# A change to a kernel

A Trainium2 kernel in raw Bass. Each change is traced through the code before it is run; then its result is given, and at the end why.

## The inputs

From the reference program:

~~~python
D_MODEL = 1024
BATCH = 1
SEQ = 256
DEPTH = 2
N_MIXERS = 2
N_HEADS = 8
HEAD_DIM = D_MODEL // N_HEADS
ATTN_WIDTH = N_HEADS * HEAD_DIM
BLOCK = 256
TOPK_BLOCKS = 3
QUERY_CHUNK = 32
CONV_WIDTH = 3
D_FF = int(math.ceil((8 * D_MODEL / 3) / 256) * 256)
N_ATTN_LAYERS = (DEPTH + 1) // 2
N_CONV_LAYERS = DEPTH // 2
EPS = 1e-6
N_A_LAYERS = DEPTH // 2
N_B_LAYERS = DEPTH - N_A_LAYERS
MIX_W = D_MODEL
MEM_LEN = 256
MEM_HEADS = 4
MEM_HEAD_DIM = 64
MEM_W = MEM_HEADS * MEM_HEAD_DIM
SEQ_MIX_W = MIX_W - MEM_W
HGRN_EXPAND = 128
HGRN_HEADS = SEQ_MIX_W // HGRN_EXPAND
HGRN_DK = HGRN_EXPAND
HGRN_DV = SEQ_MIX_W // HGRN_HEADS
HGRN_CHUNK = 64
SB_HEAD_DIM = 64
SB_HEADS = SEQ_MIX_W // SB_HEAD_DIM
SB_BLOCK = 128
A_IN_W = 4 * SEQ_MIX_W + MEM_W
B_IN_W = SEQ_MIX_W + MEM_W
N_GROUPS = 4
EXPERTS_PER_GROUP = 4
N_EXPERTS = N_GROUPS * EXPERTS_PER_GROUP
TOP_K_IN_GROUP = 2
D_EXPERT = 256
DEEPNORM_ALPHA = (2 * DEPTH) ** 0.25
DEEPNORM_BETA = (8 * DEPTH) ** -0.25
def setup_inputs(seed=0):
    out = dict(first_inputs(seed))
    for name, value in second_inputs(seed + 1).items():
        if name != "x":
            out[name + "_2"] = value
    return out
def setup_inputs(seed=0):
    import zlib
    import numpy as np
    out = dict(_drawn_inputs(seed))
    spreads = {}
    factors = {'norm_mix': 3.464,
     'norm_ffn': 4.515,
     'q_gain': 8.0,
     'k_gain': 8.0,
     'mem_2': 3.461,
     'a_gnorm_2': 8.0,
     'w_mem_kv_2': 2.999,
     'b_group_2': 8.0,
     'b_router_2': 8.0}
    for name, (base, spread) in spreads.items():
        noise = np.random.default_rng([zlib.crc32(name.encode()), seed]).standard_normal(out[name].shape)
        drawn = base * np.exp(spread * noise) if base else spread * noise
        out[name] = __import__('jax').numpy.asarray(drawn.astype(out[name].dtype))
    for name, factor in factors.items():
        out[name] = (out[name] * factor).astype(out[name].dtype)
    return out
~~~

## The kernel

This version passes the check below. Parts that the changes do not touch are left out, as marked.

~~~python
from contextlib import ExitStack, contextmanager
import concourse.bass as bass
from concourse import mybir
F32 = mybir.dt.float32
F32R = mybir.dt.float32r
U8 = mybir.dt.uint8
I32 = mybir.dt.int32
ALU = mybir.AluOpType
ACT = mybir.ActivationFunctionType
AX = mybir.AxisListType
P = 128
S = 256
TT = S // P
D = 1024
KT = D // P
NC = 512
UK = 4
RAW = 6
SPL = 3
DEPTH = 2
HEADS = 8
FF = 2816
FW = 256
NFF = FF // FW
NEXP = 16
GRP = 4
NTILE = NEXP + GRP
MIX = 768
HG = MIX // P
# ... lines 30 to 33 left out
class Count:
    def __init__(self, sem):
        self.sem, self.n, self.per, self.it = sem, 0, 0, None
    def value(self, ahead=0):
        return self.n + ahead if self.it is None else self.it * self.per + (self.n + ahead)
    def up(self, by=1):
        self.n += by
        return self.value()
# ... lines 42 to 67 left out
PLAN = stream_plan()
# ... lines 69 to 71 left out
def build(nc, A, out):
    ctx = ExitStack()
    with ctx:
        def sb(name, shape, dt=F32):
            return ctx.enter_context(nc.sbuf_tensor(name, shape, dt))
        def sem(name):
            return ctx.enter_context(nc.semaphore(name))
        raw = [sb(f"raw{i}", [P, UK, NC]) for i in range(RAW)]
        wh = [sb(f"w_high{i}", [P, UK, NC], F32R) for i in range(SPL)]
        wl = [sb(f"w_low{i}", [P, UK, NC], F32R) for i in range(SPL)]
        xs = sb("x_rows", [P, TT, D])
# ... lines 83 to 88 stand in the diff
        ah = sb("act_high", [P, 2, S], F32R)
        al = sb("act_low", [P, 2, S], F32R)
        ident = sb("ident", [P, P])
        ones = sb("ones", [P, P])
# ... lines 93 to 128 left out
        sel_turned = tv[:, :, :].rearrange("p t d -> p (t d)")[:, 0:1280].rearrange("p (w t s) -> p w t s", w=GRP + 1, t=TT)
# ... lines 130 to 132 left out
        ps = ctx.enter_context(nc.psum_tensor("ps", [P, 8, 512], F32))
        raw_loaded = [sem(f"raw_loaded{i}") for i in range(RAW)]
        cols_loaded = sem("cols_loaded")
        small_loaded = sem("small_loaded")
        masks_loaded = sem("masks_loaded")
        x_loaded = sem("x_loaded")
        ada_first = [sem(f"ada_first{i}") for i in range(6)]
# ... lines 140 to 145 stand in the diff
        act_step = sem("act_step")
        dve_step = sem("dve_step")
        ada_used = sem("ada_used")
        ada_acc = sem("ada_acc")
        sc_ready = sem("sc_ready")
        mod_sums = sem("mod_sums")
        mod_taken = sem("mod_taken")
# ... lines 153 to 157 left out
        xt_ready = sem("xt_ready")
# ... lines 159 to 161 left out
        lin_evac = sem("lin_evac")
# ... lines 163 to 166 left out
        x_ready = sem("x_ready")
# ... lines 168 to 247 left out
        def mem_wave(l, w):
# ... lines 249 to 256 left out
            return dict(heads=heads, w=4 * P, spans=((0, S), (S, 2 * S)),
                        turns=((0, 0), (P, 2 * P), (2 * P, P), (3 * P, 3 * P)), blk=HG + w, nb=1, rows=64,
# ... lines 259 to 303 left out
        def _(sp):
# ... lines 305 to 337 left out
            def gate_up(wg, wu, c0, j):
                g, u = (w.rearrange("(k p) n -> p k n", p=P) for w in (wg, wu))
                for q, k in enumerate((0, UK)):
                    load(g[:, k:k + UK, c0], u[:, k:k + UK, c0],
                         lambda r: r[:, :, 0:FW], lambda r: r[:, :, FW:2 * FW], j + q)
            def down(wd, c0, j):
                d = wd[c0, :].rearrange("(k p) (h n) -> p k h n", p=P, h=2)
                load(d[:, 0, :, :], d[:, 1, :, :], lambda r: r[:, 0:2, :], lambda r: r[:, 2:4, :], j)
            def ffn(chunks, gu, dn):
                gu(0, 0)
                n[0] += 2
                loops, rest = divmod(chunks - 1, 2)
                with looped(sp, loops, {hsp: 6, lsp: 6}) as it:
                    for r in range(2):
                        gu(it * 2 + (r + 1), 3 * r)
                        dn(it * 2 + r, 3 * r + 2)
                n[0] += 6 * loops
                for c in range(2 * loops + 1, chunks):
                    gu(c, 0)
                    dn(c - 1, 2)
                    n[0] += 3
                dn(chunks - 1, 0)
                n[0] += 1
# ... lines 361 to 364 left out
            def moe(layer):
# ... lines 366 to 376 left out
                loops = (NEXP - 1) // 2
# ... lines 378 to 428 left out
            for t in range(TT):
                sp.wait_ge(x_ready, xrd.up())
                sp.dma_start(out.rearrange("b (t p) d -> p (b t) d", p=P)[:, t, :], xs[:, t, :]).then_inc(out_done, 16)
            sp.wait_ge(out_done, 32)
        @block.gpsimd
        def _(pool):
            used = Count(ada_used)
            def ada(layer, c0, c1):
                v = A["w_ada"][layer].rearrange("(k p) n -> p k n", p=P)
                def chunk(c):
                    for q in range(2):
                        pool.wait_ge(ada_used, used.up())
                        pool.dma_start(cring[:, q, :, :], v[:, q * UK:(q + 1) * UK, bass.ds(c * NC, NC)]) \
                            .then_inc(ada_loaded[q], 16)
                if layer == c0 == 0:
                    used.n = 5
                    chunk(4)
                    gate_rows(0)
                    c0 = 5
                with looped(pool, c1 - c0, {used: 2}) as it:
                    chunk(it + c0)
            def gate_rows(layer):
                for g, c0 in enumerate((2 * D, 5 * D)):
                    pool.dma_start(gb[:, g, :], A["b_ada"][layer:layer + 1, c0:c0 + D].to_broadcast([P, D])) \
                        .then_inc(row_loaded, 16)
            xrd = Count(x_ready)
            ada(0, 0, 12)
            ada(1, 0, 8)
# ... lines 457 to 462 stand in the diff
                pool.dma_start(lnv[:, 0, :], A[f"ln_{kind}_g_2"][layer:layer + 1, :].to_broadcast([P, D])) \
                    .then_inc(row_loaded, 16)
                pool.dma_start(lnv[:, 1, :], A[f"ln_{kind}_b_2"][layer:layer + 1, :].to_broadcast([P, D])) \
                    .then_inc(row_loaded, 16)
            def router_rows(layer):
                pool.dma_start(rw[:, :, 0:4], A["w_group_2"][layer].rearrange("(k p) n -> p k n", p=P)) \
                    .then_inc(row_loaded, 16)
                pool.dma_start(rw[:, :, 4:20], A["w_router_2"][layer].rearrange("(k p) n -> p k n", p=P)) \
                    .then_inc(row_loaded, 16)
                pool.dma_start(rbias[:, 0:4], A["b_group_2"][layer:layer + 1, :].to_broadcast([P, 4])) \
# ... lines 473 to 479 stand in the diff
            for dst, src in ((mstrict, "k_strict"), (nstrict, "k_nstrict"), (nones, "k_nones")):
                pool.dma_start(dst, A[src]).then_inc(row_loaded, 16)
            pst, lnd = Count(pool_step), Count(ln_applied)
            def apply_rows(turns):
                pool.wait_ge(x_ready, xrd.up())
                pool.wait_ge(xt_ready, 4 * turns)
                if turns != 8:
                    pool.wait_ge(window_ready, 2 if turns == 7 else GRP + 4)
                pool.wait_ge(row_loaded, ROWS[turns])
                for t in range(TT):
                    pool.tensor_tensor(xs[:, t, :], xs[:, t, :], lnv[:, 0, :], ALU.mult).then_inc(pool_step, 1)
                    pool.wait_ge(pool_step, pst.up())
                    pool.tensor_tensor(xs[:, t, :], xs[:, t, :], lnv[:, 1, :], ALU.add).then_inc(ln_applied if t else pool_step, 1)
# ... lines 493 to 495 left out
            ln_rows("ffn", 0)
# ... lines 497 to 502 left out
        def _(act):
# ... lines 504 to 508 left out
            def split(j=0, waited=False):
# ... lines 510 to 515 left out
                if u >= SPL and not waited:
                    act.wait_ge(unit_used, used.up())
                act.activation(wh[u % SPL][:, :, 0:w], raw[u % RAW][:, :, 0:w], ACT.Copy).then_inc(h_split, 1)
                hsp.up()
            def ahead(upto):
                while n[0] < upto + SPL:
                    split()
                    n[0] += 1
            xt, v, hhr = Count(xt_ready), Count(v_ready), Count(hh_ready)
            rtr, xrd, x0r = Count(root_ready), Count(x_ready), Count(x0_ready)
            evac = Count(lin_evac)
# ... lines 527 to 540 left out
            def ln_rest(scale0=True):
                if scale0:
                    act.wait_ge(stat_ready, stat.up())
                    act.activation(xs[:, 0, :], xs[:, 0, :], ACT.Identity, bias=st[:, 6:7], scale=st[:, 4:5]).then_inc(scaled0, 1)
# ... lines 545 to 548 left out
            def rms_stats(first=False):
                root_table()
                for t in range(TT):
                    if not first:
                        act.wait_ge(x_ready if t else x0_ready, (xrd if t else x0r).up())
                    act.activation(tv[:, t, :], xs[:, t, :], ACT.Square, accum_out=st[:, t:t + 1]).then_inc(act_step, 1)
# ... lines 555 to 558 left out
            def transposed_mod(scale, shift, taken):
                if taken:
                    act.wait_ge(mod_taken, taken)
                for g in range(0, 4, 2):
                    act.wait_ge(xt_ready, xt.up(2))
# ... lines 564 to 568 left out
                    for j in (g, g + 1):
                        act.activation(hh[:, 2 * j:2 * j + 2, :], bank_k(j), ACT.Copy).then_inc(hh_ready, 1)
                        hhr.up()
            def transposed():
                for g in range(4):
                    act.wait_ge(xt_ready, xt.up())
                    act.activation(hh[:, 2 * g:2 * g + 2, :], bank_k(g), ACT.Copy).then_inc(hh_ready, 1)
                    hhr.up()
# ... lines 577 to 587 left out
            def pair(b=0, e=2):
                return ps[:, 2 * (lin[0] % 2) + b:2 * (lin[0] % 2) + e, :]
            def chunk_ready(ph, c):
                ahead(PLAN[ph] + 2 * c + 1)
                act.wait_ge(unit_used, PLAN[ph] + 2 * c + 2)
# ... lines 593 to 605 left out
            def head_out(src, dst):
                act.wait_ge(o_ready, orr.up())
                act.activation(dst, src, ACT.Copy).then_inc(oh_ready, 1)
# ... lines 609 to 622 left out
            def heads(waves, banks, begun=0, between=None, after_exps=None):
                def turn_out(w):
# ... lines 625 to 627 left out
                    act.activation(turned(w, waves[w])[:, :, 0:c], ps[:, o:o + 2, 0:c], ACT.Copy).then_inc(pt_evac, 1)
# ... lines 629 to 641 left out
            for c in range(6):
# ... lines 643 to 646 left out
                if c < 4:
                    act.activation(FT[:, 4 * c:4 * c + 4, :].rearrange("p k t -> p (k t)"),
                                                  pair().rearrange("p a b -> p (a b)"), ACT.Copy).then_inc(act_step, 1)
# ... lines 650 to 652 left out
                    act.activation(sq, pair().rearrange("p a b -> p (a b)"), ACT.Square).then_inc(lin_evac, 1)
                    act.wait_ge(lin_evac, evac.up())
                else:
                    if c == 4:
                        qk_rs()
                    act.activation(tv[:, :, (c - 4) * NC:(c - 3) * NC], pair(), ACT.Copy).then_inc(lin_evac, 1)
                    act.wait_ge(lin_evac, evac.up())
# ... lines 660 to 663 left out
            def wo(ph):
                ahead(PLAN[ph] + 1)
                ahead(PLAN[ph] + 4)
            def norm_first(which, taken):
                rms_stats()
                transposed_mod(*mod(which), taken)
# ... lines 670 to 676 stand in the diff
                    silr.up()
                def high():
                    act.wait_ge(at_ready, atr.up())
                    act.activation(ah[:, :, :], ps[:, 2, :].rearrange("p (k t) -> p k t", k=2), ACT.Copy).then_inc(ah_ready, 1)
                    ahr.up()
                def chunk(j):
                    high()
                    split(j)
                    silu()
                    split(j + 1, True)
                    split(j + 2)
                ahead(PLAN[ph])
                assert n[0] == PLAN[ph] + SPL
                split()
# ... lines 691 to 702 stand in the diff
            ffn("ffn0", NFF)
            ahead(PLAN["win"])
            norm_first(0, 5)
            ptk = Count(lin_taken)
            for c in range(6):
                chunk_ready("win", c)
                if c < 2:
                    i = act.activation(FT[:, 4 * c:4 * c + 4, :].rearrange("p k t -> p (k t)"),
                                       pair().rearrange("p a b -> p (a b)"), ACT.Copy)
                else:
                    i = act.activation(Z[:, 0:1024] if c % 2 == 0 else Z[:, 1024:2048],
                                       pair().rearrange("p a b -> p (a b)"), ACT.Copy)
                i.then_inc(lin_evac, 1)
                act.wait_ge(lin_evac, evac.up())
                lin[0] += 1
                if c in (2, 3, 4, 5):
                    act.wait_ge(lin_taken, ptk.up())
            ahead(PLAN["wout"])
            for g in range(2):
                act.activation(hh[:, 4 * g:4 * g + 4, :], Z[:, 1024 * g:1024 * g + 1024].rearrange("p (k t) -> p k t", k=4), ACT.Copy).then_inc(hh_ready, 1)
# ... lines 723 to 733 stand in the diff
                act.activation(mv[:, l, :, :].rearrange("p b m -> p (b m)"), pair(1, 2).rearrange("p a b -> p (a b)"), ACT.Copy).then_inc(lin_evac, 1)
# ... lines 735 to 741 stand in the diff
                act.wait_ge(lin_evac if last else act_step, (evac if last else step).up())
            def rows(c0, w):
                act.activation(tv[:, :, c0:c0 + w], pair()[:, :, 0:w], ACT.Copy).then_inc(lin_evac, 1)
                act.wait_ge(lin_evac, evac.up())
# ... lines 746 to 787 left out
            def router_high(rows_need):
                act.wait_ge(row_loaded, rows_need)
                act.activation(rwh, rw, ACT.Copy).then_inc(rw_high, 1)
# ... lines 791 to 803 left out
            def outs_high(a):
                act.wait_ge(v_ready, v.up())
                act.activation(two_heads(hh, a), two_heads(sfx, a), ACT.Copy).then_inc(hh_ready, 1)
# ... lines 807 to 823 left out
            act.wait_ge(x_ready, xrd.up())
# ... lines 825 to 829 left out
            def moe(ph, scale, shift):
                def sort_in():
                    act.wait_ge(router_sums, rsum.up())
                    act.activation(rows_h, x_parts, ACT.Copy).then_inc(rows_high, 1)
# ... lines 834 to 846 left out
                def window_in(w, ks=slice(0, KT)):
                    if w >= 2:
                        act.wait_ge(scattered, sct.up())
                    act.activation(window_h(hh, w)[:, ks, :], in_windows[:, w, ks, :], ACT.Copy).then_inc(window_high, 1)
# ... lines 851 to 855 left out
                def high():
                    act.wait_ge(at_ready, atr.up())
                    act.activation(ah[:, :, 0:P], ps[:, 1, 0:S].rearrange("p (k s) -> p k s", k=2), ACT.Copy).then_inc(ah_ready, 1)
                    ahr.up()
                def turns_out():
                    act.wait_ge(sel_turns, stn.up())
                    act.activation(sel_turned[:, 0:4, :, :].rearrange("p w t s -> p (w t s)"),
                                   ps[:, 6:8, :].rearrange("p a c -> p (a c)"), ACT.Copy).then_inc(act_step, 1)
                    act.wait_ge(act_step, step.up())
                    act.activation(sel_turned[:, 4, :, :].rearrange("p t s -> p (t s)"), ps[:, 5, 0:S], ACT.Copy).then_inc(turns_taken, 1)
                    act.wait_ge(turns_taken, ttk.up())
                def over_in():
                    act.wait_ge(over_gathered, ovg.up())
                    act.activation(in_windows[:, GRP, :, :].rearrange("p k s -> p (k s)"),
                                   ps[:, 4:6, :].rearrange("p a c -> p (a c)"), ACT.Copy).then_inc(over_taken, 1)
                    act.wait_ge(over_taken, ovt.up())
                def turn_in(w):
                    act.activation(turn_r(w), sel_turned[:, w, :, :], ACT.Copy).then_inc(turn_high, 1)
                    thi.up()
                def y_part(h):
                    act.activation(window_h(hh, GRP)[:, 4 * h:4 * h + 4, :], ps[:, 2 + h, :].rearrange("p (k s) -> p k s", s=P),
                                   ACT.Copy).then_inc(y_high, 1)
# ... lines 878 to 984 left out
        def _(dve):
# ... lines 986 to 999 left out
            def ahead(upto):
                while n[0] < upto + SPL:
                    split()
                    n[0] += 1
# ... lines 1004 to 1043 left out
            msum, mtk = Count(mod_sums), Count(mod_taken)
# ... lines 1045 to 1075 left out
            def transposed_mod(scale, shift):
                for g in range(0, 4, 2):
                    dve.wait_ge(xt_ready, xt.up())
# ... lines 1079 to 1087 left out
            def transposed_plain():
                for g in range(4):
                    low(g)
                xt.n += 4
# ... lines 1092 to 1121 left out
            def head_low(src, h, dst):
                dve.wait_ge(oh_ready, ohr.up())
                dve.tensor_tensor(dst, src, h.bitcast(F32), ALU.subtract).then_inc(ol_ready, 1)
# ... lines 1125 to 1195 left out
            def add_gated(g, after):
                dve.wait_ge(row0_ready, r0r.up())
                for t in range(TT):
# ... lines 1199 to 1201 left out
                    dve.tensor_tensor(tv[:, t, :].rearrange("p (a n) -> p a n", a=2), y,
                                         gb[:, g, :].rearrange("p (a n) -> p a n", a=2), ALU.mult).then_inc(dve_step, 1)
                    dve.wait_ge(dve_step, step.up())
                    dve.tensor_tensor(xs[:, t, :], xs[:, t, :], tv[:, t, :], ALU.add).then_inc(x_ready if t else x0_ready, 1)
                    dve.wait_ge(x_ready if t else x0_ready, (xrd if t else x0r).up())
                ahead(PLAN[after] - 1)
            ahead(PLAN["wo0"] + 1)
            ahead(PLAN["wo0"] + 2)
            add_gated(0, "ffn0")
            mod_cols(0, 1, 3)
# ... lines 1212 to 1217 stand in the diff
                    for t in range(TT):
                        sil = Z[:, t * FW:(t + 1) * FW]
                        up = ps[:, t, FW:2 * FW]
                        dve.scalar_tensor_tensor(
                            Z[:, 512 + t * FW:512 + (t + 1) * FW], sil, weight(t, c), up, ALU.mult, ALU.mult).then_inc(act_ready, 1)
                        acr.up()
                def low_part():
                    dve.wait_ge(ah_ready, ahr.up())
                    dve.tensor_tensor(al[:, :, :], ps[:, 2, :].rearrange("p (k t) -> p k t", k=2),
                                                 ah[:, :, :].bitcast(F32), ALU.subtract).then_inc(a_split, 1)
                    asp.up()
                def chunk(c, j, between=None):
                    low_part()
                    if between:
                        between()
                    split(j)
                    split(j + 1)
                    product(c)
                    split(j + 2)
                ahead(PLAN[ph])
                split()
                product(0)
                split(1)
                n[0] += 2
# ... lines 1242 to 1251 stand in the diff
                with looped(dve, loops - peeled, per) as it:
                    for r in range(2):
                        chunk(it * 2 + (r + 1 + 2 * peeled), 3 * r, extra and (lambda: extra(r, it)))
                n[0] += 6 * (loops - peeled)
                for q in range(chunks - 1 - 2 * loops):
                    chunk(2 * loops + 1 + q, 0)
                    n[0] += 3
                low_part()
            def ada_in_loop(r, it):
                ada(0, 10 + r, ft_acc[:, bass.ds(it * 2 + r, 1), :].rearrange("p a n -> p (a n)"), it)
            ffn("ffn0", NFF, lambda t, c: 1.0, ada_in_loop)
# ... lines 1263 to 1267 left out
            evac, ptk = Count(lin_evac), Count(lin_taken)
# ... lines 1269 to 1271 left out
            for c in range(6):
# ... lines 1273 to 1280 left out
                dve.wait_ge(lin_evac, evac.up())
# ... lines 1282 to 1298 left out
            for g in range(2):
                dve.wait_ge(hh_ready, hhr.up())
                dve.tensor_tensor(hl[:, 4 * g:4 * g + 4, :], Z[:, 1024 * g:1024 * g + 1024].rearrange("p (k t) -> p k t", k=4),
                                            hh[:, 4 * g:4 * g + 4, :].bitcast(F32), ALU.subtract).then_inc(h_ready, 1)
                hr.up()
            wo("wout")
            add_gated(0, "ffn1")
            rms_apply()
            transposed_mod(*mod(1))
# ... lines 1308 to 1318 stand in the diff
            q, f, kk, g = FT[:, 0:6, :], FT[:, 6:12, :], FT[:, 6:12, :], FT[:, 12:18, :]
            for c in range(7):
                ahead(PLAN["a_in"] + 2 * c + 1)
                if c == 3:
                    dve.wait_ge(lin_evac, 17)
# ... lines 1324 to 1327 left out
                if c == 4:
                    dve.wait_ge(exp_ready, exr.up())
                    dve.scalar_tensor_tensor(pfx, f, 0.0, kd, ALU.min, ALU.subtract).then_inc(dve_step, 1)
# ... lines 1331 to 1362 left out
            for l in range(9):
                m = 2 ** max(l - 1, 0)
                for u in range(2):
                    hs = half_heads(u)
                    dve.wait_ge(lev_scores, levs.up())
                    if 1 <= l < 8:
                        qb, ka, nb = halves(qd[:, hs, :], m)[:, :, 1, :], halves(kk[:, hs, :], m)[:, :, 0, :], 3 * S // (2 * m)
                        dve.tensor_tensor(qb, qb, pair_decay(m, hs, 0).to_broadcast([P, nb, m]), ALU.mult).then_inc(dve_step, 1)
                        dve.wait_ge(dve_step, step.up())
                        dve.tensor_tensor(ka, ka, pair_decay(m, hs, 1).to_broadcast([P, nb, m]), ALU.mult).then_inc(dk_ready, 1)
# ... lines 1373 to 1385 left out
            def outs_low(a):
                dve.wait_ge(hh_ready, hhr.up())
                dve.tensor_tensor(two_heads(hl, a), two_heads(sfx, a), two_heads(hh, a).bitcast(F32), ALU.subtract).then_inc(ol_ready, 1)
# ... lines 1389 to 1397 left out
            def post_norm(after, last=False):
# ... lines 1399 to 1401 left out
                for t in range(TT):
# ... lines 1403 to 1415 left out
                    for a in range(2):
                        dve.bn_stats(st[:, 32 + 12 * t + 6 * a:38 + 12 * t + 6 * a], xs[:, t, a * 512:(a + 1) * 512]).then_inc(dve_step, 1)
# ... lines 1418 to 1420 left out
                if last:
                    dve.wait_ge(row_loaded, 368)
                    for t in range(TT):
                        x = xs[:, t, :]
                        dve.scalar_tensor_tensor(x, x, st[:, 56 + 2 * t:57 + 2 * t], lnv[:, 0, :], ALU.subtract, ALU.mult).then_inc(dve_step, 1)
# ... lines 1426 to 1429 left out
                        dve.scalar_tensor_tensor(x, x, st[:, 4 + t:5 + t], lnv[:, 1, :], ALU.mult, ALU.add).then_inc(x_ready, 1)
                        dve.wait_ge(x_ready, xrd.up())
# ... lines 1432 to 1435 left out
                dve.tensor_scalar(xs[:, 1, :], xs[:, 1, :], st[:, 58:59], st[:, 5:6], ALU.subtract, ALU.mult).then_inc(x_ready, 1)
                dve.wait_ge(x_ready, xrd.up())
# ... lines 1438 to 1441 left out
            def router_low():
                dve.wait_ge(rw_high, rwc.up())
                dve.tensor_tensor(rwl, rw, rwh.bitcast(F32), ALU.subtract).then_inc(rw_low, 1)
# ... lines 1445 to 1550 left out
            def moe(ph):
                def window_in(w, ks=slice(0, KT)):
                    dve.wait_ge(window_high, whi.up())
                    dve.tensor_tensor(window_h(hl, w)[:, ks, :], in_windows[:, w, ks, :], window_h(hh, w)[:, ks, :].bitcast(F32),
                                      ALU.subtract).then_inc(window_ready, 1)
# ... lines 1556 to 1561 left out
                def low_part():
                    dve.wait_ge(ah_ready, ahr.up())
                    dve.tensor_tensor(al[:, :, 0:P], ps[:, 1, 0:S].rearrange("p (k s) -> p k s", k=2),
                                      ah[:, :, 0:P].bitcast(F32), ALU.subtract).then_inc(a_split, 1)
                    asp.up()
                def y_out(w):
                    dve.wait_ge(y_high, yhi.up())
                    dve.tensor_tensor(window_h(hl, w), ps[:, 2:4, :].rearrange("p a (k s) -> p (a k) s", s=P),
                                      window_h(hh, w).bitcast(F32), ALU.subtract).then_inc(y_low, 1)
# ... lines 1571 to 1596 left out
                for h in range(2):
                    dve.wait_ge(y_high, yhi.up())
                    dve.tensor_tensor(window_h(hl, GRP)[:, 4 * h:4 * h + 4, :], ps[:, 2 + h, :].rearrange("p (k s) -> p k s", s=P),
                                      window_h(hh, GRP)[:, 4 * h:4 * h + 4, :].bitcast(F32), ALU.subtract).then_inc(y_low, 1)
# ... lines 1601 to 1615 left out
            def sb_soft(w):
                nb = sb_buf(w)
                diagonal = nb.rearrange("p a (c t) -> p a c t", c=3)[:, :, 0:3:2, :]
                dve.wait_ge(l_ready, lr.up())
                dve.scalar_tensor_tensor(nb, sb_scores(w), 0.0, nb, ALU.max, ALU.add).then_inc(dve_step, 1)
# ... lines 1621 to 1647 left out
        def _(pe):
            lsp, used = Count(l_split), Count(unit_used)
            n = [0]
            def mm3(o, h1, l1, h2, l2, start, stop):
                pe.matmul(o, h1, h2, start=start, stop=False, skip_group_check=True)
                pe.matmul(o, h1, l2, start=False, stop=False, skip_group_check=True)
                return pe.matmul(o, l1, h2, start=False, stop=stop, skip_group_check=True)
            def unit_rows(u, bank, k0, w, first, last, rows0=False, fresh=()):
                pe.wait_ge(l_split, lsp.up())
                for t in range(TT):
                    for k in range(UK):
                        tok = slice(t * P, (t + 1) * P)
                        if t == 0 and k in fresh:
                            pe.wait_ge(ol_ready, olr.up())
                        i = mm3(bank(t)[:, 0:w], hh[:, k0 + k, tok], hl[:, k0 + k, tok],
                                wh[u % SPL][:, k, 0:w], wl[u % SPL][:, k, 0:w],
                                first and k == 0, last and k == UK - 1)
                    if rows0 and t == 0:
                        i.then_inc(row0_ready, 1)
                        r0r.up()
                i.then_inc(unit_used, 1)
                used.up()
# ... lines 1670 to 1683 stand in the diff
            lin = [0]
            def chunk(kind, w=NC, fresh=False, between=None):
                if lin[0] >= 2:
                    pe.wait_ge(lin_evac, evac.up())
                pair = 2 * (lin[0] % 2)
                for q in range(2):
                    if kind == "rows":
                        unit_rows(n[0], lambda t: ps[:, pair + t, :], UK * q, w, q == 0, q == 1)
                    else:
                        pe.wait_ge(l_split, lsp.up())
                        unit_features(n[0], pair, w // P, UK * q, q == 0, q == 1, fresh).then_inc(unit_used, 1)
                        used.up()
                    n[0] += 1
                    if between and q == 0:
                        between()
                lin[0] += 1
# ... lines 1700 to 1708 left out
            def transposes(src):
                for g in range(4):
                    for k in range(2):
                        for t in range(TT):
                            c = (2 * g + k) * P
                            i = pe.transpose(ps[:, 4 + g, k * S + t * P:k * S + (t + 1) * P], src[:, t, c:c + P], ident[:, :])
                    i.then_inc(xt_ready, 1)
                    xt.up()
            usedd, msum, mtk = Count(ada_used), Count(mod_sums), Count(mod_taken)
            ft_acc = FT[:, :, :].rearrange("p (c a) t -> p c (a t)", a=2)
            def keep_busy(count, bank):
                for _ in range(count):
                    pe.matmul(ps[:, bank, 0:P], ones[:, :], ident[:, :], start=True, stop=True)
# ... lines 1722 to 1766 left out
            pe.wait_ge(mod_taken, mtk.up())
# ... lines 1768 to 1787 left out
            def heads(waves, banks, begun=0, after_scores=None):
                def turn(w):
                    pe.wait_ge(p_ready, pr.up())
                    if w:
                        pe.wait_ge(pt_evac, pte.value(1))
                    for a in range(2):
                        for x, y in waves[w]["turns"]:
                            i = pe.transpose(ps[:, banks["turned"] + a, y:y + P], prob(w)[:, a, x:x + P], ident[:, :])
                    i.then_inc(pt_ready, 1)
                    ptr.up()
# ... lines 1798 to 1824 left out
            for c in range(6):
                chunk("features" if c < 4 else "rows", fresh=c == 0, between=second_scores if c == 5 else None)
                if 1 <= c <= 4:
                    pe.wait_ge(lin_evac, c)
# ... lines 1829 to 1834 left out
                if c == 4:
                    pe.wait_ge(mod_taken, mtk.up())
# ... lines 1837 to 1839 left out
            pe.wait_ge(lin_evac, 6)
# ... lines 1841 to 1844 left out
            keep_busy(8, 0)
            pe.wait_ge(ada_used, usedd.up(8))
            mod_cols(0, 1, 3)
            keep_busy(8, 0)
            pe.wait_ge(xn_ready, xn.up())
# ... lines 1850 to 1856 stand in the diff
                        u = n[0] + j + q
                        for t in range(TT):
                            for k in range(UK):
                                bank_of_h(fresh and t == 0, k)
                                tok = slice(t * P, (t + 1) * P)
                                i = mm3(ps[:, t, :], hh[:, UK * q + k, tok], hl[:, UK * q + k, tok],
                                        wh[u % SPL][:, k, :], wl[u % SPL][:, k, :], q == 0 and k == 0, q == 1 and k == UK - 1)
                        i.then_inc(unit_used, 1)
                        used.up()
                def turn():
                    pe.wait_ge(act_ready, acr.up(2))
                    for k in range(2):
                        for t in range(TT):
                            i = pe.transpose(ps[:, 2, k * S + t * P:k * S + (t + 1) * P],
                                             Z[:, 512 + t * FW + k * P:512 + t * FW + (k + 1) * P], ident[:, :])
                    i.then_inc(at_ready, 1)
                    atr.up()
                def down(j, first, last):
                    pe.wait_ge(a_split, asp.up())
                    pe.wait_ge(l_split, lsp.up())
                    u = n[0] + j
                    for t in range(TT):
                        for k in range(2):
                            tok = slice(t * P, (t + 1) * P)
                            for h in range(2):
                                i = mm3(ps[:, 4 + 2 * t + h, :], ah[:, k, tok], al[:, k, tok],
                                        wh[u % SPL][:, 2 * k + h, :], wl[u % SPL][:, 2 * k + h, :],
                                        first and k == 0, last and k == 1)
                        if last and t == 0:
                            i.then_inc(row0_ready, 1)
                            r0r.up()
                    i.then_inc(unit_used, 1)
                    used.up()
                gate_up(0, fresh)
                n[0] += 2
                turn()
                gate_up(0)
                down(2, True, False)
                n[0] += 3
                turn()
# ... lines 1897 to 1903 stand in the diff
                        gate_up(3 * r)
                        down(3 * r + 2, False, False)
                n[0] += 6 * loops
                for _ in range(rest):
                    turn()
                    gate_up(0)
                    down(2, False, False)
                    n[0] += 3
                turn()
                if before_last:
                    before_last()
                down(0, False, True)
                n[0] += 1
            def ffn_gate(layer):
                pe.wait_ge(ada_used, usedd.up(4))
                mod_gate(layer, 1, 0)
# ... lines 1920 to 1926 left out
            pe.wait_ge(mod_taken, mtk.up(2))
            for c in range(6):
# ... lines 1929 to 1934 left out
                chunk("features", fresh=c == 0)
            pe.wait_ge(mod_taken, mtk.up(2))
            keep_busy(34, 6)
            pe.wait_ge(h_ready, hr.up(2))
            out_rows()
# ... lines 1940 to 1969 stand in the diff
            pe.wait_ge(lin_evac, lin[0])
            heads(MEM[0], LATE_BANKS)
            pe.wait_ge(ol_ready, olr.up(2))
            dqr, exr = Count(dk_ready), Count(exp_ready)
            q, kk = FT[:, 0:6, :], FT[:, 6:12, :]
            levs, levt = Count(lev_scores), Count(lev_taken)
            for l in range(9):
                for u in range(2):
# ... lines 1978 to 1982 left out
                    for j in range(3):
                        h = 3 * u + j
                        if l < 8:
                            for t in range(TT):
                                tok = slice(t * P, (t + 1) * P)
# ... lines 1988 to 2018 left out
            def after_norm(count, fill):
                keep_busy(fill, 0)
                for t in range(TT):
                    if t:
                        pe.wait_ge(x_ready, count)
                    else:
                        pe.wait_ge(scaled0, sc0.up())
                    for g in range(4):
# ... lines 2027 to 2029 left out
                        if t:
                            i.then_inc(xt_ready, 1)
                            xt.up()
            def router():
                keep_busy(8, 0)
                pe.wait_ge(rw_low, rwlr.up())
                for t in range(TT):
                    tok = slice(t * P, (t + 1) * P)
# ... lines 2038 to 2049 left out
            def moe(applied):
# ... lines 2051 to 2108 left out
                def gate_up(c):
                    w = c // GRP
                    for q in range(2):
                        if c % GRP == 0 and (q == 0 or c == 0):
                            pe.wait_ge(window_ready, wrd.up())
                        if c == 0 and q:
                            gate_in()
                        pe.wait_ge(l_split, lsp.up())
                        u = n[0]
                        for k in range(UK):
                            i = mm3(ps[:, 0, :], window_h(hh, w)[:, UK * q + k, :], window_h(hl, w)[:, UK * q + k, :],
                                    wh[u % SPL][:, k, :], wl[u % SPL][:, k, :], q == 0 and k == 0, q == 1 and k == UK - 1)
                        i.then_inc(unit_used, 1)
                        used.up()
                        n[0] += 1
                def turn():
                    pe.wait_ge(act_ready, acr.up())
                    for k in range(2):
                        i = pe.transpose(ps[:, 1, k * P:(k + 1) * P], Z[:, 512 + k * P:512 + (k + 1) * P], ident[:, :])
                    i.then_inc(at_ready, 1)
                    atr.up()
                def down(c):
                    first, last = c % GRP == 0, c % GRP == GRP - 1
                    pe.wait_ge(a_split, asp.up())
                    pe.wait_ge(l_split, lsp.up())
                    if first and c:
                        pe.wait_ge(y_low, ylo.up())
                    u = n[0]
                    final = c == NTILE - 1
                    for a in range(2):
                        for b in range(2):
                            k, h = (b, a) if final else (a, b)
                            i = mm3(ps[:, 2 + h, :], ah[:, k, 0:P], al[:, k, 0:P], wh[u % SPL][:, 2 * k + h, :], wl[u % SPL][:, 2 * k + h, :],
                                    first and k == 0, last and k == 1)
                        if final and a == 0:
                            i.then_inc(y_half, 1)
                    i.then_inc(unit_used, 1)
                    used.up()
                    n[0] += 1
# ... lines 2148 to 2202 left out
            def sb_rest(w):
                pe.wait_ge(sp_ready, spr.up())
                for a in range(2):
                    bank, nb = sb_scores(w)[:, a, :], sb_buf(w)[:, a, :]
# ... lines 2207 to 2211 left out
            def sb_outs(w):
# ... lines 2213 to 2215 left out
                for a in range(2):
                    h, nb = 2 * w + a, sb_buf(w)[:, a, :]
# ... lines 2218 to 2240 left out
def kernel(**inputs):
# ... lines 2242 to 2267 left out
    A = {name: nc.dram_tensor(f"in_{name}", a.shape, _mybir.dt.from_np(a.dtype), kind="ExternalInput").ap()
# ... lines 2269 to 2273 left out
~~~

## The check

Each version is built for the chip and then run in the instruction-level simulator with its race detector on. The run must end, and the outputs must be finite and agree with the reference within bounds. A version can fail by a data race, a semaphore race, a deadlock, NaN or inf, wrong values, a read of memory that it has not written, or a refusal by the build. The simulator fills memory that was never written with NaN and refuses most reads of bytes that still belong to an earlier tile. The race detector takes semaphore waits and drains, with what follows from them, as order. Queue order serves between TensorE's matmuls and transposes, except in the row-tile case below; on another engine it does not order a compute instruction's write after an earlier compute instruction's read, whatever the distance. It also counts as data races, when nothing orders them, two engines on one PSUM bank and 32-partition quadrant, reads included; two matmuls from different row tiles of one tiling mode into one bank and quadrant; and two Pool instructions in which different Q7 cores both read or both write the same 16 partitions, the cores being counted from each operand's start partition. A wait on an engine's compute instruction covers its earlier compute instructions. Most reads of SBUF or PSUM bytes last written under another tensor's name are refused, padding included.

## Change 1, to the kernel above

~~~diff
--- before.py
+++ after.py
@@ -83,6 +83,9 @@
         hh = sb("h_high", [P, KT, S], F32R)
         hl = sb("h_low", [P, KT, S], F32R)
         FT = sb("features", [P, 20, S])
+        features_at = nc.sbuf_base - 20 * S * 4
+        mem_h, mem_l = (nc.alloc_sbuf_tensor_at(name, [P, KT, S], F32R, offset=features_at + i * KT * S * 4)
+                        for i, name in enumerate(("mem_t_high", "mem_t_low")))
         tv = sb("rows", [P, TT, D])
         W = sb("scratch", [P, 41 * 256])
         Z = sb("small", [P, 8 * 256])
@@ -140,6 +143,9 @@
         ada_loaded = [sem(f"ada_loaded{i}") for i in range(2)]
         row_loaded = sem("row_loaded")
         mem_loaded = sem("mem_loaded")
+        mem_turned = sem("mem_turned")
+        mem_high = sem("mem_high")
+        mem_low = sem("mem_low")
         h_split = sem("h_split")
         l_split = sem("l_split")
         unit_used = sem("unit_used")
@@ -457,6 +463,8 @@
             pool.wait_ge(x_ready, xrd.up(2))
             gate_rows(1)
             ada(1, 8, 12)
+            pool.wait_ge(xt_ready, 16)
+            pool.dma_start(tv[:, :, :], A["mem_2"].rearrange("b (t p) d -> p (b t) d", p=P)).then_inc(mem_loaded, 16)
             pool.wait_ge(x_ready, xrd.up(2))
             olr = Count(ol_ready)
             def ln_rows(kind, layer):
@@ -473,7 +481,6 @@
                     .then_inc(row_loaded, 16)
                 pool.dma_start(rbias[:, 4:20], A["b_router_2"][layer:layer + 1, :].to_broadcast([P, 16])) \
                     .then_inc(row_loaded, 16)
-            pool.dma_start(tv[:, :, :], A["mem_2"].rearrange("b (t p) d -> p (b t) d", p=P)).then_inc(mem_loaded, 16)
             pool.wait_ge(ol_ready, olr.up(len(MOBA) + len(MEM[0]) + 3))
             ln_rows("mix", 0)
             router_rows(0)
@@ -670,7 +677,11 @@
             wo("wo0")
             norm_first(1, 3)
             silr, atr, ahr = Count(sil_ready), Count(at_ready), Count(ah_ready)
-            def ffn(ph, chunks):
+            mtn = Count(mem_turned)
+            def mem_part(g):
+                act.wait_ge(mem_turned, mtn.up())
+                act.activation(mem_h[:, 2 * g:2 * g + 2, :], ps[:, 3, :].rearrange("p (k t) -> p k t", k=2), ACT.Copy).then_inc(mem_high, 1)
+            def ffn(ph, chunks, with_mem=False):
                 def silu():
                     act.wait_ge(unit_used, used.up())
                     act.activation(Z[:, 0:512].rearrange("p (t n) -> p t n", t=2), ps[:, 0:2, 0:FW], ACT.Silu).then_inc(sil_ready, 1)
@@ -691,12 +702,18 @@
                 silu()
                 split(1, True)
                 n[0] += 2
-                loops = (chunks - 1) // 2
+                peeled = 6 if with_mem else 0
+                for c in range(1, 1 + peeled):
+                    chunk(0)
+                    n[0] += 3
+                    if c >= 3:
+                        mem_part(c - 3)
+                loops = (chunks - 1 - peeled) // 2
                 with looped(act, loops, {hsp: 6, used: 6, silr: 2, atr: 2, ahr: 2}):
                     chunk(0)
                     chunk(3)
                 n[0] += 6 * loops
-                for _ in range(chunks - 1 - 2 * loops):
+                for _ in range(chunks - 1 - peeled - 2 * loops):
                     chunk(0)
                     n[0] += 3
                 high()
@@ -723,11 +740,12 @@
                 hhr.up()
             wo("wout")
             norm_first(1, 7)
-            ffn("ffn1", NFF)
+            ffn("ffn1", NFF, True)
             ahead(PLAN["mem"])
             act.wait_ge(x_ready, xrd.up())
-            transposed()
             for l in range(DEPTH):
+                if l:
+                    transposed()
                 chunk_ready("mem", l)
                 act.activation(mk[:, l, :, :].rearrange("p b m -> p (b m)"), pair(0, 1).rearrange("p a b -> p (a b)"), ACT.Copy).then_inc(act_step, 1)
                 act.wait_ge(act_step, step.up())
@@ -735,7 +753,6 @@
                 act.wait_ge(lin_evac, evac.up())
                 lin[0] += 1
             ahead(PLAN["a_in"])
-            transposed()
             def features(b0, nb, func, last=True, skip=0, scale=1.0):
                 src = pair().rearrange("p a (b t) -> p (a b) t", t=S)[:, skip:skip + nb, :]
                 act.activation(FT[:, b0:b0 + nb, :], src, func, scale=scale).then_inc(lin_evac if last else act_step, 1)
@@ -1212,6 +1229,11 @@
             rms_apply()
             transposed_mod(*mod(1))
             silr, acr, ahr, asp = Count(sil_ready), Count(act_ready), Count(ah_ready), Count(a_split)
+            mhi = Count(mem_high)
+            def mem_rest(g):
+                dve.wait_ge(mem_high, mhi.up())
+                dve.tensor_tensor(mem_l[:, 2 * g:2 * g + 2, :], ps[:, 3, :].rearrange("p (k t) -> p k t", k=2),
+                                  mem_h[:, 2 * g:2 * g + 2, :].bitcast(F32), ALU.subtract).then_inc(mem_low, 1)
             def ffn(ph, chunks, weight, extra=None, first_extra=None):
                 def product(c, r=0):
                     dve.wait_ge(sil_ready, silr.up())
@@ -1242,10 +1264,12 @@
                 loops = (chunks - 1) // 2
                 peeled = 0
                 if first_extra:
-                    for r in range(2):
-                        chunk(1 + r, 0, lambda: first_extra(r))
+                    for r in range(6):
+                        chunk(1 + r, 0, (lambda: first_extra(r)) if r < 2 else None)
                         n[0] += 3
-                    peeled = 1
+                        if r >= 2:
+                            mem_rest(r - 2)
+                    peeled = 3
                 per = {hsp: 6, lsp: 6, silr: 2, acr: 4, ahr: 2, asp: 2}
                 if extra:
                     per.update({accd: 12, usedd: 4})
@@ -1308,11 +1332,10 @@
             ffn("ffn1", NFF, lambda t, c: 1.0, first_extra=lambda r: ada(1, 10 + r, acc_of(1, 10 + r)))
             mod_gate(1, 0)
             add_gated(1, "mem")
+            ahead(PLAN["mem"] + 1)
             transposed_plain()
-            for l in range(DEPTH):
-                ahead(PLAN["mem"] + 2 * l + 1)
+            ahead(PLAN["mem"] + 3)
             ahead(PLAN["a_in"])
-            transposed_plain()
             exr, dkr, dqr = Count(exp_ready), Count(qk_in), Count(dk_ready)
             upd = Count(sums_ready)
             levs, levt = Count(lev_scores), Count(lev_taken)
@@ -1670,14 +1693,14 @@
             def bank_of_h(fresh, k):
                 if fresh and k % 2 == 0:
                     pe.wait_ge(h_ready, hr.up())
-            def unit_features(u, b0, nb, k0, first, last, fresh=False):
+            def unit_features(u, b0, nb, k0, first, last, fresh=False, x=(hh, hl)):
                 for b in range(nb):
                     o = ps[:, b0 + b // 2, (b % 2) * S:(b % 2 + 1) * S]
                     for k in range(UK):
                         bank_of_h(fresh and b == 0, k)
                         c0 = 0
                         cs = slice(c0 + b * P, c0 + (b + 1) * P)
-                        i = mm3(o, wh[u % SPL][:, k, cs], wl[u % SPL][:, k, cs], hh[:, k0 + k, :], hl[:, k0 + k, :],
+                        i = mm3(o, wh[u % SPL][:, k, cs], wl[u % SPL][:, k, cs], x[0][:, k0 + k, :], x[1][:, k0 + k, :],
                                 first and k == 0 and b % 2 == 0, last and k == UK - 1)
                 return i
             evac, r0r = Count(lin_evac), Count(row0_ready)
@@ -1850,7 +1873,18 @@
             transposes(tv)
             pe.wait_ge(mod_taken, mtk.up())
             acr, atr, asp = Count(act_ready), Count(at_ready), Count(a_split)
-            def ffn(ph, chunks, fresh=True, before_last=None):
+            mlo = Count(mem_low)
+            def mem_turn(g):
+                if g:
+                    pe.wait_ge(mem_low, mlo.up())
+                else:
+                    pe.wait_ge(mem_loaded, 16)
+                for k in range(2):
+                    for t in range(TT):
+                        c = (2 * g + k) * P
+                        i = pe.transpose(ps[:, 3, k * S + t * P:k * S + (t + 1) * P], tv[:, t, c:c + P], ident[:, :])
+                i.then_inc(mem_turned, 1)
+            def ffn(ph, chunks, fresh=True, before_last=None, with_mem=False):
                 def gate_up(j, fresh=False):
                     for q in range(2):
                         pe.wait_ge(l_split, lsp.up())
@@ -1897,7 +1931,14 @@
                 gate_up(0)
                 down(2, False, False)
                 n[0] += 3
-                loops, rest = divmod(chunks - 3, 2)
+                peeled = 4 if with_mem else 0
+                for g in range(peeled):
+                    turn()
+                    gate_up(0)
+                    mem_turn(g)
+                    down(2, False, False)
+                    n[0] += 3
+                loops, rest = divmod(chunks - 3 - peeled, 2)
                 with looped(pe, loops, {lsp: 6, used: 6, acr: 4, atr: 2, asp: 2}):
                     for r in range(2):
                         turn()
@@ -1940,30 +1981,29 @@
             keep_busy(26, 0)
             pe.wait_ge(xn_ready, xn.up())
             transposes(tv)
-            ffn("ffn1", NFF, before_last=lambda: ffn_gate(1))
-            keep_busy(32, 2)
-            pe.wait_ge(x_ready, 4)
-            pe.wait_ge(mem_loaded, 16)
-            transposes(tv)
+            ffn("ffn1", NFF, before_last=lambda: ffn_gate(1), with_mem=True)
+            pe.wait_ge(mod_taken, mtk.up())
+            pe.wait_ge(mem_low, mlo.up())
             for l in range(DEPTH):
-                if True:
-                    pe.wait_ge(lin_evac, evac.up())
+                if l:
+                    pe.wait_ge(x_ready, 4)
+                    transposes(xs)
+                pe.wait_ge(lin_evac, evac.up())
                 pair = 2 * (lin[0] % 2)
                 for q in range(2):
                     pe.wait_ge(l_split, lsp.up())
-                    unit_features(n[0], pair, 2, UK * q, q == 0, q == 1, l == 0)
+                    unit_features(n[0], pair, 2, UK * q, q == 0, q == 1, x=(mem_h, mem_l))
                     for t in range(TT):
                         for k in range(UK):
                             tok = slice(t * P, (t + 1) * P)
                             u = n[0]
-                            i = mm3(ps[:, pair + 1, t * S:(t + 1) * S], hh[:, UK * q + k, tok], hl[:, UK * q + k, tok],
+                            i = mm3(ps[:, pair + 1, t * S:(t + 1) * S], mem_h[:, UK * q + k, tok], mem_l[:, UK * q + k, tok],
                                     wh[u % SPL][:, k, 256:512], wl[u % SPL][:, k, 256:512],
                                     q == 0 and k == 0 and t == 0, q == 1 and k == UK - 1)
                     i.then_inc(unit_used, 1)
                     used.up()
                     n[0] += 1
                 lin[0] += 1
-            transposes(xs)
             for c, (kind, w) in enumerate((("features", 512), ("features", 512), ("features", 512), ("rows", 512),
                                            ("rows", 256), ("features", 512), ("features", 512))):
                 chunk(kind, w, c == 0)
~~~

### Trace

1. Hunks in order.
- Two tensors `mem_h`, `mem_l` are placed over the start of `FT`, 8192 bytes per partition each.
- Semaphores `mem_turned`, `mem_high`, `mem_low` are added.
- Pool loads `mem_2` into `tv` earlier, after `xt_ready` 16; the old load goes.
- ACT gains `mem_part` (bank 3 to `mem_h`), with 6 chunks peeled from ffn1; the first `transposed()` goes and the second moves to l = 1.
- DVE gains `mem_rest` (bank 3 minus `mem_h` to `mem_l`), with 6 chunks peeled; one `transposed_plain()` goes.
- PE's `unit_features` takes `x`; `mem_turn` transposes `tv` into bank 3; 4 chunks are peeled.
- PE's mem loop reads `mem_h`/`mem_l`. `transposes(tv)` is removed and `transposes(xs)` moves inside it at l = 1.

2. Placement. `FT` has 20*256*4 = 20480 bytes per partition. `mem_h` and `mem_l` take 2*8192 = 16384, which is blocks 0 to 15. `features_at` is formed directly after `sb("features", ...)`, so the new pair stays inside it. PE reads the pair as F32R, written by ACT and DVE under the same names. Whether layer 1's accumulators (`acc_of(1, 10 + r)`) lie in those blocks stands in lines left out, so no fault is claimed there.

3. Chunk counts, with `chunks` = 11. ACT does chunk 0, six peeled (1 to 6), then (11-1-6)//2 = 2 loops (7 to 10), rest 0. DVE has `loops` = 5 and `peeled` = 3: six unrolled, 2 loops, rest 11-1-10 = 0; its product index starts at 0*2+(0+1+6) = 7. PE does chunks 0, 1, 2, then four peeled (3 to 6), then `divmod(4, 2)` = 2 loops, rest 0. All three agree.

4. Can the mem handshake inside the chunks stall? PE's trip for chunk 3 is turn, gate_up, `mem_turn(0)`, down. ACT calls `mem_part(0)` after its chunk 3, whose last split may wait for the down of chunk 2; that down follows `mem_turn(0)` and needs only `a_split` and a unit split earlier. DVE calls `mem_rest(0)` after its chunk 3 (r = 2). PE's `mem_turn(1)` waits `mem_low` 1 after the gate_up of chunk 4, which needs act values and splits from DVE's chunk 3, already done. Middle and last trips repeat this; g = 3 falls in chunk 6 on every engine. `mem_low` ends at 4: three waits in `mem_turn`, the fourth before the mem loop. No cycle here.

5. Bank 3. ffn uses banks 0 and 1 for gate_up, 2 for the turn, 4 to 7 for down, so bank 3 is free. PE writes, then `mem_turned`, ACT reads, then `mem_high`, DVE reads, then `mem_low`, PE writes again. Each pair of engines is separated by a completion wait, as the Trainium skill's PSUM page requires per bank and quadrant.

6. `tv`. The count of `xt_ready` is needed. Each `transposes` call raises it by 4. ACT's printed consumers before ffn1 are the first norm, `norm_first(1, 3)`, `norm_first(0, 5)` and `norm_first(1, 7)`: four turns, 16. So Pool's `wait_ge(xt_ready, 16)` waits for PE's last read of `tv` before ffn1. Is the DMA landed before use? `mem_turn(0)` waits `mem_loaded` 16, a full completion. Is `tv` overwritten too soon by `add_gated(1, "mem")`? DVE has by then passed `mem_rest(3)`, which waits `mem_high` 4, after PE's last `tv` transposes. Ordered.
Can Pool reach that load in time? It first issues `ada(1, 8, 12)`, whose ring is freed by DVE's `ada(1, 10 + r)` in chunks 1 and 2, before PE needs `mem_loaded` in chunk 3. That closes.

7. The mem loop. At l = 0 PE waits `mod_taken` for the gate banks, `mem_low` 4 and `lin_evac`. At l = 1 it waits `x_ready` 4, then transposes `xs` into banks 4 to 7, after DVE's `add_gated` read them. DVE's `ahead(PLAN["mem"] + 1)` splits units through mem+3, enough for l = 1 before `transposed_plain()`. ACT's `transposed()` at l = 1 supplies `hh_ready`, after its `x_ready` wait. `h_ready` loses one group of four on the DVE side; on the PE side l = 0 no longer waits for it, while `chunk(kind, w, c == 0)` still does. Balanced.

8. Which other waits use `xt_ready`? ACT's and DVE's are relative Counts and lose one turn together with PE. Pool has an absolute one in `apply_rows(turns)`: `pool.wait_ge(xt_ready, 4 * turns)`, which the diff leaves alone. The named values are 7 and 8, with a third case that waits `window_ready` for `GRP + 4` = 8.

9. What did turns = 7 mean before? Norms gave 16, `transposes(tv)` of the memory 20, `transposes(xs)` 24, and the first `after_norm` (only t = 1 increments, four times) 28 = 4*7. That is exactly PE's last read of `xs` before Pool rewrites it with `lnv`. It goes with the first MoE, as `window_ready` 2 shows. The wait was therefore tight.

10. After the change, `mem_turn` increments `mem_turned`, not `xt_ready`. The sequence is 16, then 20 after `transposes(xs)` at l = 1, then 24 after the first `after_norm`. Pool waits for 28. Could 28 still come from elsewhere? The next increments come from the next layer's transposes, the old turn 8. Those need `xs` after the MoE and its `post_norm`, which builds on the `xs` that this same `apply_rows` produces, announced on `ln_applied`. The waits on `ln_applied` stand in lines left out; the passing kernel's data flow needs them, since Pool's in-place writes must precede the residual add.

11. Could the call sites carry new arguments? They lie in lines left out, and the diff has no hunk there; the printed `2 if turns == 7` and `ROWS[turns]` are unchanged too. The count therefore stays four short.

12. Weighing. Bank 3, the `tv` reload, the aliasing and the chunk peeling close on printed waits; only the accumulators' location stays unseen. The removed `transposes(tv)` takes four increments from `xt_ready`, and Pool's absolute wait for 28 in `apply_rows` at turn 7 sees 24. Pool stops, `ln_applied` does not come, and the engines waiting on it stop as well. This holds on every schedule, so the forecast is a deadlock.

Verdict before the run: it deadlocks (chance of passing: 4 in 100).

### Result

The version deadlocked.

~~~text
DeadlockException: Deadlock detected!
simulate(): machine quiescent with 20 timeline(s) still parked — deadlock:
  core 0 I-1232: parked on SemWait { wait: SyncWait { sync_type: semaphore, id: 138, ant_name: Some("xt_ready"), wait_mode: sem_ge_imm, wait_value: Some(28), wait_reg: None }, receive_overhead_ns: 8 }
  core 0 I-2130: parked on SemWait { wait: SyncWait { sync_type: semaphore, id: 192, ant_name: Some("over_gathered"), wait_mode: sem_ge_imm, wait_value: Some(1), wait_reg: None }, receive_overhead_ns: 8 }
  core 0 I-4298: parked on SemWait { wait: SyncWait { sync_type: semaphore, id: 165, ant_name: Some("ah_ready"), wait_mode: sem_ge_imm, wait_value: Some(26), wait_reg: None }, receive_overhead_ns: 7 }
[cut]
~~~

## Trying a fix

Steps 8 to 12 found this: the parked wait on xt_ready for 28 is `pool.wait_ge(xt_ready, 4 * turns)` at turns 7, and only 24 arrives. The target must drop by one turn, keeping the argument, which also selects `ROWS[turns]` and the window_ready target.

~~~diff
--- before.py
+++ after.py
@@ -490,5 +490,5 @@
             def apply_rows(turns):
                 pool.wait_ge(x_ready, xrd.up())
-                pool.wait_ge(xt_ready, 4 * turns)
+                pool.wait_ge(xt_ready, 4 * (turns - 1))
                 if turns != 8:
                     pool.wait_ge(window_ready, 2 if turns == 7 else GRP + 4)
~~~

At turns 7 the wait becomes 24, the count after PE's t = 1 transposes of the first `after_norm`, so Pool still writes `xs` only after they end. Later calls shift by the same four, and the first wait for 16 precedes the removed turn and stays. The risks are a left-out absolute count of `xt_ready`, or a fault hidden behind the deadlock, such as an accumulator overwritten under `mem_h`. The run passed the memory phase without a refusal, which makes these less likely. Chance of passing: 86 in 100.

The patched version passed the check.

The run confirms that the lowered wait cures the deadlock in the simulator and that nothing hidden behind it fails the check; the patched version was not run on a chip. The patch adds no order beyond what is needed: Pool still waits for the last `after_norm` transposes of `xs`, and the whole change is kept. That no absolute count of `xt_ready` in left-out lines needed mending was a guess, which the pass bears out.

## Why change 1 failed

A wait for at least a count passes only once the semaphore has reached it; the message and the code show this. Before the change the memory's `transposes(tv)` supplied the turn that `4 * turns` counted. A chip would hang too (not run): the Trainium skill's page on hangs lists unsatisfiable semaphore waits as a cause.

The trace in hindsight. Steps 8 to 10 decided it, and they hold: the absolute wait, its old sum and the new one. Step 6 calls the first norm a printed consumer, but its call stands in lines left out. Recounts agree: chunks 1 + 6 + 4 on ACT, `divmod(4, 2)` on PE, 2 × 8192 bytes inside 20480.

Step 10 rested on left-out waits on `ln_applied`, and step 11 on left-out call sites; the count in the message settles the argument 7. Step 2 left the place of layer 1's accumulators open, and step 5's claim that bank 3 is free also rests partly on unseen lines. The patched version passes with all of that unchanged, which settles both for the simulator only. The trace named no second fault, and the run showed none.

To carry over. When a change adds, removes or reroutes increments of a semaphore, recount every absolute wait on it on all engines, including those in untouched functions. A relative counter follows only if its own steps are changed to match, and a constant such as `4 * turns` does not follow at all.
